# A change to a kernel

A Trainium2 kernel in Tile. Each change is traced through the code before it is run; then its result is given, and at the end why.

## The inputs

From the reference program:

~~~python
D_MODEL = 1024
BATCH = 1
SEQ = 1024
DEPTH = 2
N_A = max(1, DEPTH // 2)
N_B = DEPTH - N_A
HGRN_HEADS = 8
HGRN_DK = D_MODEL // HGRN_HEADS
HGRN_DV = D_MODEL // HGRN_HEADS
HGRN_FDIM = HGRN_HEADS * HGRN_DK
HGRN_CHUNK = 16
SB_HEADS = 8
SB_HEAD_DIM = 128
SB_DIM = SB_HEADS * SB_HEAD_DIM
SB_QBLOCK = 128
PEER_HEADS = 4
PEER_NKEYS = 128
PEER_N = PEER_NKEYS * PEER_NKEYS
PEER_DK = 256
PEER_TOPK = 16
PEER_TOKEN_BLOCK = 128
NORM_EPS = 1e-6
kernel_name = 'hgrn2_stickbreak_peer_yoco'
_drawn_inputs = setup_inputs
def setup_inputs(seed: int = 0) -> dict:
    key = jax.random.key(seed)
    ks = jax.random.split(key, 22)
    D = D_MODEL
    def nrm(k, shape, std):
        return jax.random.normal(k, shape, jnp.float32) * std
    return {
        'x': nrm(ks[0], (BATCH, SEQ, D), 1.0),
        'c': nrm(ks[1], (BATCH, D), 1.0),
        'ada_w': nrm(ks[2], (DEPTH, D, 6 * D), 0.5 * D ** -0.5),
        'ada_b': nrm(ks[3], (DEPTH, 6 * D), 0.02),
        'norm_mix_g': 1.0 + nrm(ks[4], (DEPTH, D), 0.02),
        'norm_ffn_g': 1.0 + nrm(ks[5], (DEPTH, D), 0.02),
        'hgrn_w_in': nrm(ks[6], (N_A, D, 2 * HGRN_FDIM + 2 * D), D ** -0.5),
        'hgrn_lb_logits': nrm(ks[7], (N_A + 1, HGRN_FDIM), 0.5),
        'hgrn_onorm_g': 1.0 + nrm(ks[8], (N_A, D), 0.02),
        'hgrn_w_out': nrm(ks[9], (N_A, D, D), D ** -0.5),
        'kv_ada_w': nrm(ks[10], (D, 2 * D), 0.5 * D ** -0.5),
        'kv_ada_b': nrm(ks[11], (2 * D,), 0.02),
        'kv_norm_g': 1.0 + nrm(ks[12], (D,), 0.02),
        'kv_w': nrm(ks[13], (D, 2 * SB_DIM), D ** -0.5),
        'sb_w_q': nrm(ks[14], (N_B, D, SB_DIM), D ** -0.5),
        'sb_w_out': nrm(ks[15], (N_B, SB_DIM, D), SB_DIM ** -0.5),
        'peer_w_q': nrm(ks[16], (DEPTH, D, PEER_HEADS * PEER_DK), D ** -0.5),
        'peer_subkeys': nrm(ks[17], (DEPTH, PEER_HEADS, 2, PEER_NKEYS, PEER_DK // 2), (PEER_DK // 2) ** -0.5),
        'peer_u': nrm(ks[18], (DEPTH, PEER_N, D), D ** -0.5),
        'peer_v': nrm(ks[19], (DEPTH, PEER_N, D), PEER_HEADS ** -0.5),
        'final_norm_g': 1.0 + nrm(ks[20], (D,), 0.02),
    }
def setup_inputs(seed=0):
    import zlib
    import numpy as np
    out = dict(_drawn_inputs(seed))
    spreads = {}
    factors = {'norm_mix_g': 6.387,
     'norm_ffn_g': 37.152,
     'hgrn_lb_logits': 3.934,
     'hgrn_onorm_g': 8.0,
     'kv_ada_b': 6.29,
     'kv_norm_g': 28.028,
     'final_norm_g': 8.099}
    for name, (base, spread) in spreads.items():
        noise = np.random.default_rng([zlib.crc32(name.encode()), seed]).standard_normal(out[name].shape)
        drawn = base * np.exp(spread * noise) if base else spread * noise
        out[name] = __import__('jax').numpy.asarray(drawn.astype(out[name].dtype))
    for name, factor in factors.items():
        out[name] = (out[name] * factor).astype(out[name].dtype)
    return out
~~~

## The kernel

This version passes the check below.

~~~python
import math
from contextlib import ExitStack, nullcontext
import numpy as np
import concourse.bass as bass
import concourse.tile as tile
from concourse import mybir
from concourse.masks import make_identity
from concourse._compat import with_exitstack
F32 = mybir.dt.float32
I32 = mybir.dt.int32
U32 = mybir.dt.uint32
AF = mybir.ActivationFunctionType
ALU = mybir.AluOpType
PSUM = bass.MemoryType.PSUM
DRAM = bass.MemoryType.DRAM
EPS = 1e-6
G0 = [[0, 1], [2, 3, 4], [5, 6, 7]]
G1 = [[0, 1, 2, 3], [4, 5, 6, 7]]
GH, GMAX = 3, 4
TAIL = 2
PRE = 0
FREE = 1
ULEAD, RLEAD = 200, 90
W4, SEL, RB = 2, 2, GMAX + 1
BIG = -1e30
NEG = -3.0e38
T0, PERIOD = 305.0, 207.0
W0 = [(5, 230), (250, T0 + 2 * PERIOD - 25), (T0 + 1.8 * PERIOD, T0 + 5 * PERIOD - 60)]
W1 = [(T0 + 4.7 * PERIOD, T0 + 8.2 * PERIOD), (T0 + 7.9 * PERIOD, T0 + 11.8 * PERIOD)]
@with_exitstack
def tile_model(ctx, tc, x, cin, small, ada, w_in, w_out, kvada, kvw, sbq, sbo, wq, subk, tab0, tab1, out):
    nc = tc.nc
    V, S, G, T = nc.vector, nc.scalar, nc.gpsimd, nc.tensor
    cp = ctx.enter_context(tc.tile_pool(name="cp", bufs=1))
    sp = ctx.enter_context(tc.tile_pool(name="sp", bufs=1))
    bp = ctx.enter_context(tc.tile_pool(name="bp", bufs=1))
    pp = ctx.enter_context(tc.tile_pool(name="pp", bufs=1, space=PSUM))
    dp = ctx.enter_context(tc.tile_pool(name="dp", bufs=1, space=DRAM))
    BUFS = dict(wt=4, h=8, T=2, K=2, gu=4, gv=5, hn2=2, bc=2, bg=1, gs=1, st=1)
    PBUFS = dict(ps=2, pj=2, po=1, pq=1)
    seq = [0]
    def unit(tag, shape=(128, 1024)):
        seq[0] += 1
        return bp.tile(list(shape), F32, tag=tag, name=f"{tag}_{seq[0]}", bufs=BUFS[tag])
    def ktile():
        return unit("K", (128, 11, 128 * GH))
    def group_tile(n=GMAX):
        t = unit("T", (128, 1024 * GMAX))
        spare = [t[:, 1024 * i:1024 * i + 1024] for i in range(n, GMAX)]
        return t[:, 0:1024 * n].rearrange("p (k t) -> p k t", k=8), spare
    def parts(t):
        f = t.rearrange("p a w -> p (a w)")
        return [f[:, 1024 * i:1024 * i + 1024] for i in range(4)]
    def at(t):
        tc.cur_priority = int(20 * t) + 10
    def sm(tag, shape, dt=F32, bufs=2):
        seq[0] += 1
        return sp.tile(list(shape), dt, tag=tag, name=f"{tag}_{seq[0]}", bufs=bufs)
    def bank(tag="ps"):
        seq[0] += 1
        return pp.tile([128, 512], F32, tag=tag, name=f"{tag}_{seq[0]}", bufs=PBUFS[tag])
    last = {}
    def after(key):
        return tc.issue_after(last[key]) if key in last else nullcontext()
    def load(dst, ap):
        last["load"] = nc.sync.dma_start(out=dst, in_=ap).ins
    def hold(ap, places):
        if not places:
            return wload(ap)
        t = places.pop(0)
        load(t, ap)
        return t.rearrange("p (k n) -> p k n", k=8)
    def wload(ap, tag="wt", shape=(128, 8, 128)):
        t = unit(tag, shape)
        load(t if len(shape) == 2 else t.rearrange("p k n -> p (k n)"), ap)
        return t
    crow, trow = unit("wt", (128, 1024))[0:1, :], unit("wt", (128, 1024))[0:1, :]
    nc.sync.dma_start(out=crow, in_=cin)
    sml = cp.tile([128, small.shape[1]], F32, name="sml")
    nc.sync.dma_start(out=sml, in_=small)
    adab = sml[:, 8:104]
    nmg, nfg = sml[:, 104:120], sml[:, 120:136]
    kvg, kvb = sml[:, 136:144], sml[:, 144:160]
    fin = sml[:, 184:192]
    ong, lbl = sml[:, 160:168], sml[:, 168:184]
    ident = cp.tile([128, 128], F32, name="ident")
    make_identity(nc, ident)
    anti = cp.tile([128, 128], F32, name="anti")
    G.memset(anti, 0.0)
    G.affine_select(out=anti, in_=anti, compare_op=ALU.not_equal, fill=1.0, base=-127, pattern=[[1, 128]], channel_multiplier=1)
    ones = cp.tile([128, 128], F32, name="ones")
    G.memset(ones, 1.0)
    nhalf = cp.tile([128, GH, 8], F32, name="nhalf")
    G.memset(nhalf, -0.5)
    iota16 = cp.tile([128, 16], F32, name="iota16")
    G.iota(iota16, pattern=[[1, 16]], base=0, channel_multiplier=0, allow_small_or_imprecise_dtypes=True)
    amask = cp.tile([128, 128], F32, name="amask")
    G.memset(amask, 0.0)
    G.affine_select(out=amask, in_=amask, compare_op=ALU.is_gt, fill=BIG, base=-127, pattern=[[1, 128]], channel_multiplier=1)
    start = cp.tile([128, GH * 8, 16], F32, name="start")
    G.memset(start, 0.0)
    G.memset(start[:, :, 0:1], 1.0)
    rq = cp.tile([128, 4, 4, 32], F32, name="rq")
    G.memset(rq, 0.0)
    for j in range(4):
        G.affine_select(out=rq[:, :, j, :], in_=rq[:, :, j, :], compare_op=ALU.not_equal, fill=1.0, base=0, pattern=[[-32, 4], [-1, 32]], channel_multiplier=1)
    qmask = cp.tile([128, 4], F32, name="qmask")
    delta = cp.tile([128, 32], F32, name="delta")
    G.memset(delta, 0.0)
    for j in range(4):
        G.affine_select(out=delta, in_=delta, compare_op=ALU.not_equal, fill=1.0, base=-32 * j, pattern=[[-1, 32]], channel_multiplier=1)
    V.tensor_reduce(out=qmask, in_=rq[:, :, 0, :], axis=mybir.AxisListType.X, op=ALU.add)
    def zero_where(t, pattern, base, cm, op):
        G.affine_select(out=t, in_=t, compare_op=op, fill=0.0, base=base, pattern=pattern, channel_multiplier=cm)
    mk = []
    for lvl in range(3):
        m = sm("qr", [128, 128 * GMAX], bufs=1)[:, 0:128]
        G.memset(m, 1.0)
        if lvl == 0:
            zero_where(m, [[1, 128]], 0, -1, ALU.is_ge)
            v3 = m.rearrange("p (c j) -> p c j", j=16)
            zero_where(v3, [[-16, 8], [0, 16]], 0, 1, ALU.is_ge)
        else:
            B = 16 << (lvl - 1)
            v3 = m.rearrange("p (c two j) -> p c two j", two=2, j=B)
            G.memset(v3[:, :, 0, :], 0.0)
            z = v3[:, :, 1, :]
            n = 128 // (2 * B)
            zero_where(z, [[-2 * B, n], [0, B]], 0, 1, ALU.is_ge)
            zero_where(z, [[2 * B, n], [0, B]], B - 1, -1, ALU.is_ge)
        mi = cp.tile([128, 128], I32, name=f"mk{lvl}")
        V.tensor_copy(mi, m)
        mk.append(mi)
    NSC = 2
    scTs = []
    for i in range(NSC):
        t = cp.tile([128, 128], F32, name=f"scT{i}")
        G.memset(t, 0.0)
        scTs.append(t)
    hts = [unit("h") for _ in range(8)]
    def row_bcast(col, k0, n, tag):
        ps = bank(tag)
        for k in range(n):
            T.matmul(ps[:, 128 * k:128 * k + 128], lhsT=col[:, k0 + k:k0 + k + 1].to_broadcast([128, 128]), rhs=ident, start=True, stop=True)
        return ps
    S.activation(trow, crow, AF.Tanh, scale=0.5)
    V.scalar_tensor_tensor(crow, trow, 1.0, crow, op0=ALU.add, op1=ALU.mult)
    act_c = unit("hn2")
    for half in range(2):
        c = slice(512 * half, 512 * half + 512)
        ps = bank()
        T.matmul(ps, lhsT=ones[0:1, :], rhs=crow[:, c], start=True, stop=True)
        S.activation(act_c[:, c], ps, AF.Copy, scale=0.5)
    lb = cp.tile([128, 8], F32, name="lb")
    fb = cp.tile([128, 8], F32, name="fb")
    fa = cp.tile([128, 8], F32, name="fa")
    onh = cp.tile([128, 8], F32, name="onh")
    V.tensor_sub(lb, lbl[:, 0:8], lbl[:, 8:16])
    S.activation(lb, lb, AF.Sigmoid)
    V.tensor_scalar(out=fb, in0=lb, scalar1=-0.5, scalar2=0.5, op0=ALU.mult, op1=ALU.add)
    V.tensor_scalar(out=fa, in0=lb, scalar1=0.5, scalar2=0.5, op0=ALU.mult, op1=ALU.add)
    V.tensor_scalar_mul(onh, ong, 0.5)
    modc = [cp.tile([128, 48], F32, name=f"modc{l}") for l in range(2)]
    modk = cp.tile([128, 16], F32, name="modk")
    def mod_cols(dst, src_ap, n, bias, tags):
        acc = sm("macc", [128, 16])
        for g in range(n):
            w = tags[g % len(tags)]
            w = unit(w, (128, 1024)) if isinstance(w, str) else w
            load(w, src_ap[g])
            V.scalar_tensor_tensor(w, w, 1.0, act_c, op0=ALU.mult, op1=ALU.mult, accum_out=acc[:, g:g + 1])
        V.tensor_add(dst[:, 0:n], acc[:, 0:n], bias)
    LATE = ["gv", "gv", "gu"]
    def mod(l, m, tags):
        mod_cols(modc[l][:, 8 * m:8 * m + 8], ada[l, 8 * m:8 * m + 8], 8, adab[:, 48 * l + 8 * m:48 * l + 8 * m + 8], tags)
    def fold_gain(scale, gain):
        V.scalar_tensor_tensor(scale, scale, 1.0, gain, op0=ALU.add, op1=ALU.mult)
    def mods_mix(l, tags):
        mod(l, 0, tags[:8])
        mod(l, 1, tags[-8:])
        fold_gain(modc[l][:, 8:16], nmg[:, 8 * l:8 * l + 8])
    def mods_ffn(l):
        mod(l, 2, LATE)
        mod(l, 3, LATE)
        mod(l, 4, LATE)
        fold_gain(modc[l][:, 32:40], nfg[:, 8 * l:8 * l + 8])
    def mods_out(l):
        mod(l, 5, LATE)
    def rstd_of(src, scratch, tag):
        n = len(scratch)
        ss = sm(f"ss_{tag}", [128, 2])
        for i, t in enumerate(scratch):
            S.activation(t, src[:, 1024 // n * i:1024 // n * (i + 1)], AF.Square, accum_out=ss[:, i:i + 1])
        r = sm(f"rstd_{tag}", [128, 1])
        if n == 2:
            G.tensor_tensor(out=ss[:, 0:1], in0=ss[:, 0:1], in1=ss[:, 1:2], op=ALU.add)
        G.tensor_scalar(out=r, in0=ss[:, 0:1], scalar1=1.0 / 1024, scalar2=EPS, op0=ALU.mult, op1=ALU.add)
        G.tensor_tensor(out=r, in0=r, in1=nhalf[:, 0, 0:1], op=ALU.pow)
        return r
    def normed(h, dst):
        r = rstd_of(h, [dst], "mix")
        S.activation(dst, h, AF.Copy, scale=r)
        return dst
    def normed_blocks(blocks):
        return [normed(hts[b], t) for b, t in zip(blocks, parts(ktile()))]
    def norm_T(hs, dst, scale, shift, rev=False):
        for half in range(2):
            ps = bank()
            for j in range(4):
                k = 4 * half + j
                T.matmul(ps[:, 128 * j:128 * j + 128], lhsT=hs[:, 128 * k:128 * k + 128], rhs=anti if rev else ident, start=True, stop=True)
            for j in range(4):
                k = 4 * half + j
                src = ps[:, 128 * j:128 * j + 128]
                if j % 2:
                    last["norm"] = S.activation(dst[:, k, :], src, AF.Identity, scale=scale[:, k:k + 1], bias=shift[:, k:k + 1]).ins
                else:
                    V.tensor_scalar(out=dst[:, k, :], in0=src, scalar1=scale[:, k:k + 1], scalar2=shift[:, k:k + 1], op0=ALU.mult, op1=ALU.add)
    def blk(i):
        return slice(128 * i, 128 * i + 128)
    def mix_row(l):
        g = unit("gs")
        for half in range(2):
            S.copy(g[:, 512 * half:512 * half + 512], row_bcast(modc[l], 16 + 4 * half, 4, "ps"))
        return g
    def mix_out(oT, blocks, w_ap, l, t0, t1):
        n = len(blocks)
        at(t0)
        gsb = mix_row(l)
        for half in range(2):
            at(t0 + (t1 - t0) * half / 2)
            ws = [wload(w_ap[4 * half + c]) for c in range(4)]
            for i, b in enumerate(blocks):
                at(t0 + (t1 - t0) * (half * n + i) / (2 * n))
                ps = bank()
                for c in range(4):
                    for k in range(8):
                        T.matmul(ps[:, blk(c)], lhsT=oT[:, k, blk(i)], rhs=ws[c][:, k, :], start=(k == 0), stop=(k == 7))
                V.tensor_tensor(out=ps, in0=gsb[:, 512 * half:512 * half + 512], in1=ps, op=ALU.mult)
                hh = hts[b][:, 512 * half:512 * half + 512]
                V.tensor_tensor(out=hh, in0=hh, in1=ps, op=ALU.add)
    state = unit("st", (128, 8, 128))
    G.memset(state, 0.0)
    R = {}
    sc_i = [0]
    def hgrn_group(blocks, t0, t1):
        at(t0)
        d = t1 - t0
        n = len(blocks)
        hT, _ = group_tile(n)
        for b in blocks:
            if b in G0[0]:
                load(hts[b], x[blk(b), :])
            else:
                with tc.issue_after(last["w_in"]):
                    load(hts[b], x[blk(b), :])
        with after("norm0"):
            hss = normed_blocks(blocks)
        for i, hs in enumerate(hss):
            norm_T(hs, hT[:, :, blk(i)], modc[0][:, 8:16], modc[0][:, 0:8])
        oT, spare = group_tile(n)
        last["w_in"] = last["load"]
        r8 = sm("r8", [128, GH, 8])
        for hd in range(8):
            at(t0 + 0.67 * d * hd / 8)
            hgrn_head(n, hd, hT, oT, r8, ["gv"] * PRE if blocks == G0[1] and hd == 0 else [])
            if hd == 3:
                gsb = mix_row(0)
            if hd % 4 == 3:
                norm_heads(n, hd // 4, oT, r8)
        last["w_in"] = last["load"]
        mix_route(oT, blocks, gsb, spare, t0 + 0.67 * d, t1)
    def mix_route(oT, blocks, gsb, spare, t0, t1):
        n = len(blocks)
        d = t1 - t0
        when = [t0 + d * (0.2 + 0.8 * i / n) for i in range(n)]
        at(t0)
        if 0 not in skt:
            skt[0] = bp.tile([128, 8, 128], F32, tag="skt", name="skt0", bufs=1)
            nc.sync.dma_start(out=skt[0], in_=subk[0])
        hT, spare2 = group_tile(n)
        held = spare + spare2 + parts(ktile())
        early_ws = []
        if blocks == G0[0]:
            work = [hts[7 - i] for i in range(n)]
            early_ws = hts[2:6]
        else:
            p = parts(ktile())
            work = p[:n]
            held += hts[blocks[-1] + 1:] + p[n:]
            early_ws = held[8:]
        ws = []
        def part_mix(half, i):
            b = blocks[i]
            ps = bank()
            for c in range(4):
                for k in range(8):
                    T.matmul(ps[:, blk(c)], lhsT=oT[:, k, blk(i)], rhs=ws[c][:, k, :], start=(k == 0), stop=(k == 7))
            V.tensor_tensor(out=ps, in0=gsb[:, 512 * half:512 * half + 512], in1=ps, op=ALU.mult)
            hh = hts[b][:, 512 * half:512 * half + 512]
            V.tensor_tensor(out=hh, in0=hh, in1=ps, op=ALU.add)
        early = 1 if len(held) >= 8 else n
        for half in range(2):
            at(t0)
            ws[:] = [hold(w_out[4 * half + c], early_ws if half else []) for c in range(4)]
            if half == 0:
                for i in range(n):
                    part_mix(0, i)
        for i in range(early):
            part_mix(1, i)
        wqs = []
        for j in range(8):
            at(when[0])
            wqs.append(hold(wq[0, j], held))
        last["wq"] = last["load"]
        for i, b in enumerate(blocks):
            if early <= i + 1 < n:
                at(when[i] + 0.1 * d / n)
                part_mix(1, i + 1)
            at(when[i])
            with after("norm") if i else nullcontext():
                hs = normed(hts[b], work[i])
            norm_T(hs, hT[:, :, blk(i)], modc[0][:, 32:40], modc[0][:, 24:32])
            sc = work[i].rearrange("p (j m) -> p j m", j=8)
            for j in range(8):
                ps = bank("pj")
                for k in range(8):
                    T.matmul(ps[:, 0:128], lhsT=wqs[j][:, k, :], rhs=hT[:, k, blk(i)], start=(k == 0), stop=(k == 7))
                qr = sm("qr", [128, 128 * GMAX], bufs=1)
                S.copy(qr[:, 0:128], ps[:, 0:128])
                ps = bank()
                T.matmul(ps[:, 0:128], lhsT=qr[:, 0:128], rhs=skt[0][:, j, :], start=True, stop=True)
                c = S.copy(sc[:, j], ps[:, 0:128])
                if i == 0 and j == 7:
                    norm7.append(c.ins)
                if i == 0 and j == FREE:
                    last["norm0"] = c.ins
                    norm00.append(c.ins)
            with after("best") if i else nullcontext():
                best_of(0, b, sc)
            best0.append(last["best"])
    def best_of(l, b, sc):
        eg = sm("eg", [128, 2, 64], bufs=GMAX)
        for j in range(8):
            if j % 2 == 0:
                s, ix = sm("s", [128, 2, 16]), sm("ix", [128, 2, 16], U32)
            top16(s[:, j % 2, :], ix[:, j % 2, :], sc[:, j], sc[:, j])
            if j % 2:
                pick(eg, j // 2, s, ix)
        R[l, b] = route(l, b, eg)
    def norm_heads(n, half, oT, r8):
        r = r8[:, 0:n, 4 * half:4 * half + 4]
        V.tensor_scalar(out=r, in0=r, scalar1=1.0 / 128, scalar2=EPS, op0=ALU.mult, op1=ALU.add)
        G.tensor_tensor(out=r, in0=r, in1=nhalf[:, 0:n, 0:4], op=ALU.pow)
        for i in range(n):
            ps = bank()
            for j in range(4):
                T.matmul(ps[:, blk(j)], lhsT=r8[:, i, 4 * half + j:4 * half + j + 1].to_broadcast([128, 128]), rhs=ident, start=True, stop=True)
            o = oT[:, 4 * half:4 * half + 4, blk(i)]
            last["tail"] = V.tensor_tensor(out=o, in0=o, in1=ps.rearrange("p (a t) -> p a t", a=4), op=ALU.mult).ins
    def hgrn_head(n, hd, hT, oT, r8, tags):
        W = 128 * n
        kt = ktile()
        q1, q2, q3, q0, k0, P, kd, k1, vv, k2, k3 = (kt[:, i, 0:W] for i in range(11))
        thq, thf, thg = q1, q2, q3
        fg, kk, kT = k0, k1, P
        gt = oT[:, hd, 0:W]
        sq = k2
        for m in range(4):
            w = wload(w_in[hd, m], tags[m] if m < len(tags) else "wt")
            ps = bank("pj")
            pw = ps[:, 0:W]
            if m != 2:
                for k in range(8):
                    T.matmul(pw, lhsT=w[:, k, :], rhs=hT[:, k, 0:W], start=(k == 0), stop=(k == 7))
            else:
                for i in range(n):
                    for k in range(8):
                        T.matmul(ps[:, blk(i)], lhsT=hT[:, k, blk(i)], rhs=w[:, k, :], start=(k == 0), stop=(k == 7))
            if m == 0:
                S.activation(thf, pw, AF.Tanh, scale=0.5)
                S.activation(fg, thf, AF.Identity, scale=fb[:, hd:hd + 1], bias=fa[:, hd:hd + 1])
                V.tensor_scalar_max(fg, fg, lb[:, hd:hd + 1])
                S.activation(kk, fg, AF.Copy, scale=-0.5, bias=0.5)
                V.tensor_tensor_scan(out=P, data0=start[:, 0:8 * n].rearrange("p c j -> p (c j)"), data1=fg, initial=1.0, op0=ALU.max, op1=ALU.mult)
                V.reciprocal(out=kd, in_=P)
                V.tensor_tensor(out=kd, in0=kd, in1=kk, op=ALU.mult)
            elif m == 1:
                S.activation(thq, pw, AF.Tanh, scale=0.5)
                V.scalar_tensor_tensor(q0, thq, 1.0, pw, op0=ALU.add, op1=ALU.mult)
                V.tensor_tensor(out=q0, in0=q0, in1=P, op=ALU.mult)
            elif m == 2:
                S.copy(vv, pw)
            else:
                S.activation(thg, pw, AF.Tanh, scale=0.5)
                V.scalar_tensor_tensor(gt, thg, 1.0, pw, op0=ALU.add, op1=ALU.mult)
        F = sm("F", [128, 6, GH * 8], bufs=1)
        L32, L64, L128 = sm("L32", [128, GH * 4]), sm("L64", [128, GH * 2]), sm("L128", [128, GH])
        Pc = P.rearrange("p (c two j) -> p c two j", two=2, j=16)
        Le, Lo = Pc[:, :, 0, 15], Pc[:, :, 1, 15]
        a32, a64 = (t.rearrange("p (c two) -> p c two", two=2)[:, 0:m] for t, m in ((L32, 2 * n), (L64, n)))
        G.tensor_tensor(out=L32[:, 0:4 * n], in0=Le, in1=Lo, op=ALU.mult)
        G.tensor_tensor(out=L64[:, 0:2 * n], in0=a32[:, :, 0], in1=a32[:, :, 1], op=ALU.mult)
        G.tensor_tensor(out=L128[:, 0:n], in0=a64[:, :, 0], in1=a64[:, :, 1], op=ALU.mult)
        def fac(i, a):
            return F[:, i, 0:8 * n].rearrange("p (m a c) -> p m a c", a=2, c=a)
        f1, g1, f2, g2, f3, g3 = fac(0, 1), fac(3, 1), fac(1, 2), fac(4, 2), fac(2, 4), fac(5, 4)
        f1w, g1w, f2w, g2w = fac(0, 2), fac(3, 2), fac(1, 4), fac(4, 4)
        G.memset(f1[:, :, 0, 0], 1.0)
        G.tensor_copy(f1[:, :, 1, 0], Le)
        G.tensor_copy(g1[:, :, 0, 0], L32[:, 0:4 * n])
        G.tensor_copy(g1[:, :, 1, 0], Lo)
        for t, tw, g, gw, L, m, c in ((f2, f1w, g2, g1w, a32, 2 * n, 2), (f3, f2w, g3, g2w, a64, n, 4)):
            G.tensor_copy(t[:, :, 0, :], tw[:, :, 0, :])
            G.tensor_tensor(out=t[:, :, 1, :], in0=tw[:, :, 1, :], in1=L[:, :, 0:1].to_broadcast([128, m, c]), op=ALU.mult)
            G.tensor_copy(g[:, :, 1, :], gw[:, :, 1, :])
            G.tensor_tensor(out=g[:, :, 0, :], in0=gw[:, :, 0, :], in1=L[:, :, 1:2].to_broadcast([128, m, c]), op=ALU.mult)
        def scaled(eng, o, i, f):
            r = "p (c j) -> p c j"
            eng.tensor_tensor(out=o.rearrange(r, j=16), in0=i.rearrange(r, j=16), in1=f.to_broadcast([128, 8 * n, 16]), op=ALU.mult)
        scaled(V, k0, kd, P.rearrange("p (c j) -> p c j", j=16)[:, :, 15:16])
        scaled(G, q1, q0, F[:, 0, 0:8 * n, None])
        scaled(G, k1, kd, F[:, 3, 0:8 * n, None])
        scaled(G, q2, q0, F[:, 1, 0:8 * n, None])
        scaled(G, k2, kd, F[:, 4, 0:8 * n, None])
        scaled(G, q3, q0, F[:, 2, 0:8 * n, None])
        scaled(G, k3, kd, F[:, 5, 0:8 * n, None])
        pk = bank()
        for i in range(n):
            T.transpose(pk[:, blk(i)], k3[:, blk(i)], ident)
        S.copy(kT, pk[:, 0:W])
        hp = bank("po")
        po, pss = hp[:, 0:384], hp[:, 384:384 + GH]
        for i in range(n):
            c = blk(i)
            c0 = slice(128 * i, 128 * i + 64)
            c1 = slice(128 * i + 64, 128 * i + 128)
            ps = bank()
            T.matmul(ps[:, 0:128], lhsT=kd[:, c], rhs=q0[:, c], start=True, stop=True)
            T.matmul(ps[:, 128:256], lhsT=k0[:, c], rhs=q0[:, c], start=True, stop=True)
            T.matmul(ps[:, 256:384], lhsT=k1[:, c], rhs=q1[:, c], start=True, stop=True)
            T.matmul(ps[0:64, 384:448], lhsT=k2[:, c0], rhs=q2[:, c1], start=True, stop=True)
            sT = scTs[sc_i[0] % NSC]
            sc_i[0] += 1
            for lvl in range(3):
                V.copy_predicated(sT, mk[lvl], ps[:, 128 * lvl:128 * lvl + 128])
            S.copy(sT[0:64, 64:128], ps[0:64, 384:448])
            T.matmul(po[:, c], lhsT=vv[:, c], rhs=sT, start=True, stop=False)
            T.matmul(po[:, c], lhsT=state[:, hd, :], rhs=q3[:, c], start=False, stop=True)
            pst = bank()[:, 0:128]
            T.matmul(pst, lhsT=kT[:, c], rhs=vv[:, c], start=True, stop=True)
            V.scalar_tensor_tensor(state[:, hd, :], state[:, hd, :], L128[:, i:i + 1], pst, op0=ALU.mult, op1=ALU.add)
        S.activation(sq, po[:, 0:W], AF.Square)
        V.scalar_tensor_tensor(oT[:, hd, 0:W], po[:, 0:W], onh[:, hd:hd + 1], gt, op0=ALU.mult, op1=ALU.mult)
        for i in range(n):
            T.matmul(pss[:, i:i + 1], lhsT=sq[:, blk(i)], rhs=ones[:, 0:1], start=True, stop=True)
        V.tensor_copy(r8[:, 0:n, hd], pss[:, 0:n])
    skt, norm00, norm7, best0 = {}, [], [], []
    def route_group(l, blocks, t0, t1):
        at(t0)
        n = len(blocks)
        if l not in skt:
            skt[l] = bp.tile([128, 8, 128], F32, tag="skt", name=f"skt{l}", bufs=1)
            nc.sync.dma_start(out=skt[l], in_=subk[l])
        hT, _ = group_tile()
        for i, hs in enumerate(normed_blocks(blocks)):
            norm_T(hs, hT[:, :, blk(i)], modc[l][:, 32:40], modc[l][:, 24:32])
        t = ktile().rearrange("p a w -> p (a w)")
        sc = [t[:, 1024 * i:1024 * i + 1024].rearrange("p (j m) -> p j m", j=8) for i in range(n)]
        for j in range(8):
            at(t0 + 0.4 * (t1 - t0) * j / 8)
            w = wload(wq[l, j])
            ps = bank("pj")
            for k in range(8):
                T.matmul(ps[:, 0:128 * n], lhsT=w[:, k, :], rhs=hT[:, k, 0:128 * n], start=(k == 0), stop=(k == 7))
            qr = sm("qr", [128, 128 * GMAX], bufs=1)
            S.copy(qr[:, 0:128 * n], ps[:, 0:128 * n])
            ps = bank()
            for i in range(n):
                T.matmul(ps[:, blk(i)], lhsT=qr[:, blk(i)], rhs=skt[l][:, j, :], start=True, stop=True)
            for i in range(n):
                S.copy(sc[i][:, j], ps[:, blk(i)])
        for i, b in enumerate(blocks):
            at(t0 + (t1 - t0) * (0.1 + 0.9 * i / n))
            best_of(l, b, sc[i])
    def top16(val, idx, src, work):
        V.max(out=val[:, 0:8], in_=src)
        V.max_index(out=idx[:, 0:8], in_max=val[:, 0:8], in_values=src)
        V.match_replace(out=work, in_to_replace=val[:, 0:8], in_values=src, imm_value=NEG)
        V.max(out=val[:, 8:16], in_=work)
        V.max_index(out=idx[:, 8:16], in_max=val[:, 8:16], in_values=work)
    def pick(eg, h, s, ix):
        cand = sm("cand", [128, 16, 16], bufs=1)
        V.tensor_tensor(out=cand, in0=s[:, 0, :, None].to_broadcast([128, 16, 16]), in1=s[:, 1, None, :].to_broadcast([128, 16, 16]), op=ALU.add)
        src = cand.rearrange("p a b -> p (a b)")
        flat = sm("flat", [128, 16], U32)
        top16(eg[:, 1, 16 * h:16 * h + 16], flat, src, src)
        ixf, hlf = sm("ixf", [128, 2, 16]), sm("hlf", [128, 2, 16])
        V.tensor_copy(ixf, ix)
        hl = sm("hl", [128, 2, 16], U32)
        V.tensor_scalar(out=hl[:, 0], in0=flat, scalar1=4, op0=ALU.logical_shift_right, scalar2=None)
        V.tensor_scalar(out=hl[:, 1], in0=flat, scalar1=15, op0=ALU.bitwise_and, scalar2=None)
        V.tensor_copy(hlf, hl)
        oh = sm("oh", [128, 2, 16, 16], bufs=1)
        V.tensor_tensor(out=oh, in0=hlf[:, :, :, None].to_broadcast([128, 2, 16, 16]), in1=iota16[:, None, None, :].to_broadcast([128, 2, 16, 16]), op=ALU.is_equal)
        V.tensor_tensor(out=oh, in0=oh, in1=ixf[:, :, None, :].to_broadcast([128, 2, 16, 16]), op=ALU.mult)
        e12 = sm("e12", [128, 2, 16])
        V.tensor_reduce(out=e12, in_=oh, axis=mybir.AxisListType.X, op=ALU.add)
        last["best"] = V.scalar_tensor_tensor(eg[:, 0, 16 * h:16 * h + 16], e12[:, 0], 128.0, e12[:, 1], op0=ALU.mult, op1=ALU.add).ins
    def route(l, b, eg):
        best = eg[:, 1, :].rearrange("p (h k) -> p h k", h=4)
        eu = sm("eu", [128, 4, 16], I32, bufs=RB)
        ids = eg[:, 0, :].rearrange("p (h k) -> p h k", h=4)
        if l + b == 0:
            for j in range(4):
                V.tensor_copy(eu[:, j], ids[:, j])
        else:
            V.tensor_copy(eu, ids)
        mx = sm("mx", [128, 4])
        V.tensor_copy(mx, best[:, :, 0])
        V.tensor_tensor(out=best, in0=best, in1=mx[:, :, None].to_broadcast([128, 4, 16]), op=ALU.subtract)
        S.activation(best, best, AF.Exp)
        sm4 = sm("sm4", [128, 4])
        V.tensor_reduce(out=sm4, in_=best, axis=mybir.AxisListType.X, op=ALU.add)
        V.reciprocal(out=sm4, in_=sm4)
        V.tensor_tensor(out=best, in0=best, in1=sm4[:, :, None].to_broadcast([128, 4, 16]), op=ALU.mult)
        return eg, eu, best
    def spread(l, b):
        eg = R[l, b][0]
        ps = bank("pq")
        for q in range(4):
            T.matmul(ps[:, 64 * q:64 * q + 64], lhsT=rq[:, q].rearrange("t j u -> t (j u)"), rhs=eg[:, 0, :], start=True, stop=True)
        ev = sm("ev", [128, 4, 16], I32)
        p4 = ps[:, 0:256].rearrange("p (q h i) -> p q h i", q=4, h=4)
        for j in range(4):
            r = slice(32 * j, 32 * j + 32)
            V.tensor_copy(ev[r], p4[r, :, j, :])
        return ev
    hn2s, bcs, gates, w4s, finrow = {}, {}, {}, {}, []
    def full_row(col, tag):
        t = unit(tag)
        for k in (0, 4):
            S.copy(t[:, 128 * k:128 * k + 512], row_bcast(col, k, 4, "pq"))
        return t
    def peer_rows(l):
        bcs[l] = []
        for c in (32, 24):
            bcs[l].append(full_row(modc[l][:, c:c + 8], "bc"))
    def peer_input(l, b):
        h = hts[b]
        hn2 = unit("hn2")
        r = rstd_of(h, [hn2], "ffn")
        if l + b:
            V.scalar_tensor_tensor(hn2, h, r, bcs[l][0], op0=ALU.mult, op1=ALU.mult)
        else:
            S.activation(hn2, h, AF.Copy, scale=r)
            G.tensor_tensor(out=hn2, in0=hn2, in1=bcs[l][0], op=ALU.mult)
        (V if l + b else G).tensor_tensor(out=hn2, in0=hn2, in1=bcs[l][1], op=ALU.add)
        hn2s[l, b] = hn2
    def peer_u(l, b, i, order=0):
        n = 8 * l + b
        eg, eu, best = R[l, b]
        u_tab = tab0[0] if l == 0 else tab1[0]
        hn2 = hn2s[l, b]
        c0, nc_ = (0, 16) if order else (i, 4)
        if order:
            hids = [sm("hid", [128, 4, 4], bufs=4) for _ in range(4)]
            seq_u = [(k, j) for j in range(4) for k in range(16)]
        else:
            hids = [sm("hid", [128, 4, 4], bufs=4)]
            seq_u = [(k, j) for k in range(i, i + 4) for j in range(4)]
        for m, (k, j) in enumerate(seq_u):
            at(T0 + PERIOD * (n + (c0 + m / 4) / 16) - ULEAD)
            u = unit("gu")
            G.indirect_dma_start(out=u, out_offset=None, in_=u_tab, in_offset=bass.IndirectOffsetOnAxis(ap=eu[:, j, k:k + 1], axis=0))
            hid = hids[(k - c0) // 4]
            V.scalar_tensor_tensor(u, u, 1.0, hn2, op0=ALU.mult, op1=ALU.mult, accum_out=hid[:, k % 4, j:j + 1])
        for c, hid in enumerate(hids):
            i = c0 + 4 * c
            wt = sm("w", [128, 4, 4], bufs=2)
            S.activation(wt, hid, AF.Gelu)
            w4 = sm("w4", [128, 4, 4, 4], bufs=W4)
            V.tensor_tensor(out=wt, in0=wt, in1=best[:, :, i:i + 4].rearrange("p j i -> p i j"), op=ALU.mult)
            V.tensor_tensor(out=w4, in0=wt.rearrange("p i j -> p j i")[:, :, :, None].to_broadcast([128, 4, 4, 4]), in1=qmask[:, None, None, :].to_broadcast([128, 4, 4, 4]), op=ALU.mult)
            w4s[l, b, i] = w4
    def peer_sel(l, b, i):
        w4 = w4s.pop((l, b, i))
        ps = bank("pq")
        for j in range(4):
            T.matmul(ps[32 * j:32 * j + 32, 0:16], lhsT=delta, rhs=w4[:, j].rearrange("p i q -> p (i q)"), start=True, stop=True)
        sel = sm("sel", [128, 16, 32], bufs=SEL)
        V.tensor_tensor(out=sel, in0=delta[:, None, :].to_broadcast([128, 16, 32]), in1=ps[:, 0:16, None].to_broadcast([128, 16, 32]), op=ALU.mult)
        return sel
    vas = {}
    def peer_v(l, b, i0):
        n = 8 * l + b
        v_tab = tab0[1] if l == 0 else tab1[1]
        if i0 == 0:
            at(T0 + PERIOD * n)
            vas[1] = spread(l, b)
            vas[0] = pp.tile([128, 1024], F32, tag="va", name=f"va_{l}_{b}", bufs=1)
        va, ev = vas[0], vas[1]
        at(T0 + PERIOD * (n + i0 / 16))
        sel = peer_sel(l, b, i0)
        for i in range(i0, i0 + 4):
            at(T0 + PERIOD * (n + i / 16))
            vs = []
            for q in range(4):
                v = unit("gv" if n < 15 or i % 2 == 0 else "gu")
                G.indirect_dma_start(out=v, out_offset=None, in_=v_tab, in_offset=bass.IndirectOffsetOnAxis(ap=ev[:, q, i:i + 1], axis=0))
                vs.append(v)
            for q0 in (0, 2):
                for half in range(2):
                    for q in (q0, q0 + 1):
                        T.matmul(va[32 * q:32 * q + 32, 512 * half:512 * half + 512], lhsT=sel[:, 4 * (i - i0) + q, :], rhs=vs[q][:, 512 * half:512 * half + 512], start=(i == 0), stop=(i == 15))
        if i0 < 12:
            return
        at(T0 + PERIOD * (n + 1))
        if b == 0:
            gates[l] = full_row(modc[l][:, 40:48], "bg")
        h = hts[b]
        for half in range(2):
            c = slice(512 * half, 512 * half + 512)
            V.tensor_tensor(out=va[:, c], in0=gates[l][:, c], in1=va[:, c], op=ALU.mult)
            V.tensor_tensor(out=h[:, c], in0=h[:, c], in1=va[:, c], op=ALU.add)
        if l == 1:
            r = rstd_of(h, [va], "out")
            V.scalar_tensor_tensor(h, h, r, finrow[0], op0=ALU.mult, op1=ALU.mult)
            nc.sync.dma_start(out=out[blk(b), :], in_=h)
    def peer_start(l, b):
        at(T0 + PERIOD * (8 * l + b) - ULEAD - RLEAD)
        if l > b:
            peer_rows(l)
        if l == b == 1:
            finrow.append(full_row(fin, "st"))
        peer_input(l, b)
    kD = dp.tile([8, 128, 8, 128], F32, name="kD")
    vD = dp.tile([8, 128, 8, 128], F32, name="vD")
    def attn_group(blocks, t0, t1):
        at(t0)
        d = t1 - t0
        n = len(blocks)
        W = 128 * n
        r0 = 7 - blocks[-1]
        old = slice(r0 + n, 8)
        hs = normed_blocks(blocks)
        hT, _ = group_tile()
        for i in range(n):
            norm_T(hs[i], hT[:, :, blk(i)], modc[1][:, 8:16], modc[1][:, 0:8])
        qT, _ = group_tile()
        for j in range(8):
            at(t0 + d * (0.02 + 0.09 * j / 8))
            w = wload(sbq[j])
            ps = bank("pj")
            for k in range(8):
                T.matmul(ps[:, 0:W], lhsT=w[:, k, :], rhs=hT[:, k, 0:W], start=(k == 0), stop=(k == 7))
            S.copy(qT[:, j, 0:W], ps[:, 0:W])
        hT, _ = group_tile()
        for i in range(n):
            norm_T(hs[i], hT[:, :, blk(n - 1 - i)], modk[:, 8:16], modk[:, 0:8], rev=True)
        for hd in range(8):
            at(t0 + d * (0.12 + 0.58 * hd / 8))
            kt = ktile()
            kh, vh, th, st = parts(kt)
            kh, vh = (t.rearrange("p (a t) -> p a t", a=8) for t in (kh, vh))
            for j, t, spill in ((hd, kh, kD), (8 + hd, vh, vD)):
                w = wload(kvw[j])
                if blocks[0] > 0:
                    nc.sync.dma_start(out=t[:, old, :], in_=spill[hd, :, old, :])
                ps = bank("pj")
                if j < 8:
                    for k in range(8):
                        T.matmul(ps[:, 0:W], lhsT=w[:, k, :], rhs=hT[:, k, 0:W], start=(k == 0), stop=(k == 7))
                else:
                    for i in range(n):
                        for k in range(8):
                            T.matmul(ps[:, blk(i)], lhsT=hT[:, k, blk(i)], rhs=w[:, k, :], start=(k == 0), stop=(k == 7))
                S.copy(t[:, r0:r0 + n, :], ps[:, 0:W].rearrange("p (i t) -> p i t", i=n))
                if blocks[-1] < 7:
                    nc.sync.dma_start(out=spill[hd, :, r0:r0 + n, :], in_=t[:, r0:r0 + n, :])
            for i, b in enumerate(blocks):
                attn_head(b, qT[:, hd, blk(i)], kh, vh, th, st)
        mix_out(qT, blocks, sbo, 1, t0 + 0.7 * d, t0 + 0.8 * d)
        route_group(1, blocks, t0 + 0.8 * d, t1)
    def attn_head(b, qT, kh, vh, th, st):
        n = b + 1
        L = 128 * n
        for h0 in range(0, n, 4):
            m = min(4, n - h0)
            ps = bank("pj")
            i0 = 7 - b + h0
            o = ps[:, 0:128 * m]
            T.matmul(o, lhsT=qT, rhs=kh[:, i0:i0 + m, :].rearrange("p a t -> p (a t)"), start=True, stop=(h0 > 0))
            if h0 == 0:
                T.matmul(ps[:, 0:128], lhsT=ident, rhs=amask, start=False, stop=True)
            S.activation(th[:, 128 * h0:128 * (h0 + m)], o, AF.Tanh, scale=0.5 / math.sqrt(128.0))
        V.memset(st[:, 0:1], 1.0)
        V.tensor_scalar(out=st[:, 1:L], in0=th[:, 0:L - 1], scalar1=-0.5, scalar2=0.5, op0=ALU.mult, op1=ALU.add)
        V.tensor_tensor_scan(out=st[:, 1:L], data0=st[:, 1:L], data1=ones[:, 0:1].to_broadcast([128, L - 1]), initial=1.0, op0=ALU.mult, op1=ALU.mult)
        V.scalar_tensor_tensor(th[:, :L], th[:, :L], 1.0, st[:, :L], op0=ALU.add, op1=ALU.mult)
        po = bank("po")
        for h0 in range(0, n, 4):
            m = min(4, n - h0)
            ps = bank()
            for j in range(m):
                T.transpose(ps[:, blk(j)], th[:, blk(h0 + j)], ident)
            S.copy(st[:, 128 * h0:128 * (h0 + m)], ps[:, 0:128 * m])
        for j in range(n):
            T.matmul(po[:, 0:128], lhsT=vh[:, 7 - b + j, :], rhs=st[:, blk(j)], start=(j == 0), stop=(j == n - 1))
        S.activation(qT, po[:, 0:128], AF.Copy, scale=0.5)
    def late_mods():
        mods_out(0)
        mod_cols(modk, kvada, 16, kvb, LATE)
        fold_gain(modk[:, 8:16], kvg)
        mods_mix(1, LATE)
        mod(1, 2, LATE)
        for m in range(3, 6 - TAIL):
            mod(1, m, LATE)
    def tail_mods():
        with after("tail"), after("wq"):
            for m in range(6 - TAIL, 6):
                mod(1, m, LATE)
            fold_gain(modc[1][:, 32:40], nfg[:, 8:16])
    at(0)
    mods_mix(0, ["gv"] * 5 + ["gu"] * 3 + hts[2:] + parts(ktile())[:2])
    at(30)
    mods_ffn(0)
    at(120)
    peer_rows(0)
    at(60)
    late_mods()
    for grp, w in zip(G0, W0):
        hgrn_group(grp, *w)
        if grp is G0[0]:
            at(240)
            tail_mods()
    order = [(l, b) for l in range(2) for b in range(8)]
    with tc.issue_after(norm00[0]):
        peer_start(*order[0])
    peer_u(*order[0], 0, 1)
    with tc.issue_after(norm7[0]), tc.issue_after(best0[0]):
        peer_start(*order[1])
    for n, (l, b) in enumerate(order):
        for i in range(0, 16, 4):
            peer_v(l, b, i)
            if n < 15:
                peer_u(*order[n + 1], i)
            if i == 12 and n < 14:
                peer_start(*order[n + 2])
        for grp, w in zip(G1, W1):
            if l == 0 and grp[-1] == b:
                attn_group(grp, *w)
def chunked(w):
    k, n = w.shape
    return w.reshape(8, 128, n // 128, 128).transpose(2, 1, 0, 3).reshape(n // 128, 128, 1024)
def chunked_cols(w):
    k, n = w.shape
    return w.T.reshape(n // 128, 128, 1024)
def cols(v):
    return v.reshape(-1, 128).T
def layout(x, c, ada_w, ada_b, norm_mix_g, norm_ffn_g, hgrn_w_in, hgrn_lb_logits, hgrn_onorm_g, hgrn_w_out,
           kv_ada_w, kv_ada_b, kv_norm_g, kv_w, sb_w_q, sb_w_out, peer_w_q, peer_subkeys, peer_u, peer_v, final_norm_g):
    small = np.concatenate([cols(c), cols(ada_b), cols(norm_mix_g), cols(norm_ffn_g), cols(kv_norm_g), cols(kv_ada_b),
                            cols(hgrn_onorm_g), cols(hgrn_lb_logits), cols(final_norm_g)], axis=1)
    win = chunked(hgrn_w_in[0]).reshape(4, 8, 128, 1024)[[1, 0, 2, 3]].transpose(1, 0, 2, 3)
    return [
        x.reshape(1024, 1024), c, small, np.stack([chunked_cols(ada_w[0]), chunked_cols(ada_w[1])]), win, chunked(hgrn_w_out[0]),
        chunked_cols(kv_ada_w), chunked(kv_w), chunked(sb_w_q[0]), chunked(sb_w_out[0]),
        np.stack([chunked(peer_w_q[0]), chunked(peer_w_q[1])]),
        peer_subkeys.transpose(0, 4, 1, 2, 3).reshape(2, 128, 8, 128),
        (peer_u[0], peer_v[0]), (peer_u[1], peer_v[1]),
    ]
_NAMES = ["x", "c", "small", "ada", "w_in", "w_out", "kvada", "kvw", "sbq", "sbo", "wq", "subk", "tab0", "tab1"]
def build(nc, arrs):
    import concourse.tile as _tile
    feed, args = {}, []
    def put(name, a):
        a = np.ascontiguousarray(a)
        feed[f"in_{name}_dram"] = a
        return nc.dram_tensor(f"in_{name}_dram", a.shape, mybir.dt.from_np(a.dtype), kind="ExternalInput").ap()
    for name, a in zip(_NAMES, arrs):
        if isinstance(a, tuple):
            args.append(tuple(put(f"{name}{i}", p) for i, p in enumerate(a)))
        else:
            args.append(put(name, a))
    args.append(nc.dram_tensor("out_0_dram", (1024, 1024), F32, kind="ExternalOutput").ap())
    with _tile.TileContext(nc, schedule_with_timeline_sim=True) as tc:
        tile_model(tc, *args)
    return feed
def kernel(**inputs):
    import concourse.bacc as _bacc
    from concourse.bass_utils import run_bass_kernel_spmd as _run
    arrs = layout(**{k: np.asarray(v) for k, v in inputs.items()})
    nc = _bacc.Bacc("TRN2", target_bir_lowering=False, num_devices=1)
    feed = build(nc, arrs)
    r = _run(nc, [feed], core_ids=[0])
    return r.results[0]["out_0_dram"].reshape(1, 1024, 1024)
~~~

## The check

Each version is built for the chip and then run in the instruction-level simulator with its race detector on. The run must end, and the outputs must be finite and agree with the reference within bounds. A version can fail by a data race, a semaphore race, a deadlock, NaN or inf, wrong values, a read of memory that it has not written, or a refusal by the build. The simulator fills memory that was never written with NaN and refuses most reads of bytes that still belong to an earlier tile. Tile gives a tile its slot at its first write; tiles of one tag take their slots in the order in which the code first writes them, while other ready work may be reordered; a deadlock over slots is found when the kernel is built. The race detector takes semaphore waits and drains, with what follows from them, as order. Queue order serves between TensorE's matmuls and transposes, except in the row-tile case below; on another engine it does not order a compute instruction's write after an earlier compute instruction's read, whatever the distance. It also counts as data races, when nothing orders them, two engines on one PSUM bank and 32-partition quadrant, reads included; two matmuls from different row tiles of one tiling mode into one bank and quadrant; and two Pool instructions in which different Q7 cores both read or both write the same 16 partitions, the cores being counted from each operand's start partition. A wait on an engine's compute instruction covers its earlier compute instructions. Most reads of SBUF or PSUM bytes last written under another tensor's name are refused, padding included.

## Change 1, to the kernel above

~~~diff
--- before.py
+++ after.py
@@ -36,7 +36,7 @@
     bp = ctx.enter_context(tc.tile_pool(name="bp", bufs=1))
     pp = ctx.enter_context(tc.tile_pool(name="pp", bufs=1, space=PSUM))
     dp = ctx.enter_context(tc.tile_pool(name="dp", bufs=1, space=DRAM))
-    BUFS = dict(wt=4, h=8, T=2, K=2, gu=4, gv=5, hn2=2, bc=2, bg=1, gs=1, st=1)
+    BUFS = dict(wt=4, h=8, T=2, K=2, gu=4, gv=5, hn2=2, bc=2, gs=1, st=1, vp=1)
     PBUFS = dict(ps=2, pj=2, po=1, pq=1)
     seq = [0]
     def unit(tag, shape=(128, 1024)):
@@ -100,16 +100,12 @@
     start = cp.tile([128, GH * 8, 16], F32, name="start")
     G.memset(start, 0.0)
     G.memset(start[:, :, 0:1], 1.0)
-    rq = cp.tile([128, 4, 4, 32], F32, name="rq")
-    G.memset(rq, 0.0)
-    for j in range(4):
-        G.affine_select(out=rq[:, :, j, :], in_=rq[:, :, j, :], compare_op=ALU.not_equal, fill=1.0, base=0, pattern=[[-32, 4], [-1, 32]], channel_multiplier=1)
     qmask = cp.tile([128, 4], F32, name="qmask")
     delta = cp.tile([128, 32], F32, name="delta")
     G.memset(delta, 0.0)
     for j in range(4):
         G.affine_select(out=delta, in_=delta, compare_op=ALU.not_equal, fill=1.0, base=-32 * j, pattern=[[-1, 32]], channel_multiplier=1)
-    V.tensor_reduce(out=qmask, in_=rq[:, :, 0, :], axis=mybir.AxisListType.X, op=ALU.add)
+    V.tensor_reduce(out=qmask, in_=ident.rearrange("t (q u) -> t q u", q=4), axis=mybir.AxisListType.X, op=ALU.add)
     def zero_where(t, pattern, base, cm, op):
         G.affine_select(out=t, in_=t, compare_op=op, fill=0.0, base=base, pattern=pattern, channel_multiplier=cm)
     mk = []
@@ -501,7 +497,7 @@
         V.tensor_scalar(out=hl[:, 0], in0=flat, scalar1=4, op0=ALU.logical_shift_right, scalar2=None)
         V.tensor_scalar(out=hl[:, 1], in0=flat, scalar1=15, op0=ALU.bitwise_and, scalar2=None)
         V.tensor_copy(hlf, hl)
-        oh = sm("oh", [128, 2, 16, 16], bufs=1)
+        oh = sm("oh", [128, 512], bufs=1).rearrange("p (a b c) -> p a b c", a=2, b=16)
         V.tensor_tensor(out=oh, in0=hlf[:, :, :, None].to_broadcast([128, 2, 16, 16]), in1=iota16[:, None, None, :].to_broadcast([128, 2, 16, 16]), op=ALU.is_equal)
         V.tensor_tensor(out=oh, in0=oh, in1=ixf[:, :, None, :].to_broadcast([128, 2, 16, 16]), op=ALU.mult)
         e12 = sm("e12", [128, 2, 16])
@@ -529,18 +525,24 @@
         eg = R[l, b][0]
         ps = bank("pq")
         for q in range(4):
-            T.matmul(ps[:, 64 * q:64 * q + 64], lhsT=rq[:, q].rearrange("t j u -> t (j u)"), rhs=eg[:, 0, :], start=True, stop=True)
+            for j in range(4):
+                T.matmul(ps[32 * j:32 * j + 32, 16 * q:16 * q + 16], lhsT=ident[:, 32 * q:32 * q + 32], rhs=eg[:, 0, 16 * j:16 * j + 16], start=True, stop=True)
         ev = sm("ev", [128, 4, 16], I32)
-        p4 = ps[:, 0:256].rearrange("p (q h i) -> p q h i", q=4, h=4)
-        for j in range(4):
-            r = slice(32 * j, 32 * j + 32)
-            V.tensor_copy(ev[r], p4[r, :, j, :])
+        V.tensor_copy(ev, ps[:, 0:64].rearrange("p (q i) -> p q i", q=4))
         return ev
     hn2s, bcs, gates, w4s, finrow = {}, {}, {}, {}, []
     def full_row(col, tag):
         t = unit(tag)
         for k in (0, 4):
             S.copy(t[:, 128 * k:128 * k + 512], row_bcast(col, k, 4, "pq"))
+        return t
+    def quarter_rows(col):
+        t = sm("bg", [128, 256], bufs=1)
+        for k in (0, 4):
+            ps = row_bcast(col, k, 4, "pq")
+            for c in (k // 2, k // 2 + 1):
+                p = slice(32 * c, 32 * c + 32)
+                S.copy(t[p, :], ps[p, 256 * (c % 2):256 * (c % 2) + 256])
         return t
     def peer_rows(l):
         bcs[l] = []
@@ -609,22 +611,29 @@
                 v = unit("gv" if n < 15 or i % 2 == 0 else "gu")
                 G.indirect_dma_start(out=v, out_offset=None, in_=v_tab, in_offset=bass.IndirectOffsetOnAxis(ap=ev[:, q, i:i + 1], axis=0))
                 vs.append(v)
-            for q0 in (0, 2):
-                for half in range(2):
-                    for q in (q0, q0 + 1):
-                        T.matmul(va[32 * q:32 * q + 32, 512 * half:512 * half + 512], lhsT=sel[:, 4 * (i - i0) + q, :], rhs=vs[q][:, 512 * half:512 * half + 512], start=(i == 0), stop=(i == 15))
+            for q in range(4):
+                for c in range(4):
+                    T.matmul(va[32 * c:32 * c + 32, 256 * q:256 * q + 256], lhsT=sel[:, 4 * (i - i0) + q, :], rhs=vs[q][:, 256 * c:256 * c + 256], start=(i == 0 and q % 2 == 0), stop=(i == 15), skip_group_check=True)
         if i0 < 12:
             return
         at(T0 + PERIOD * (n + 1))
         if b == 0:
-            gates[l] = full_row(modc[l][:, 40:48], "bg")
+            gates[l] = quarter_rows(modc[l][:, 40:48])
         h = hts[b]
+        prod = unit("vp")
         for half in range(2):
             c = slice(512 * half, 512 * half + 512)
-            V.tensor_tensor(out=va[:, c], in0=gates[l][:, c], in1=va[:, c], op=ALU.mult)
-            V.tensor_tensor(out=h[:, c], in0=h[:, c], in1=va[:, c], op=ALU.add)
+            r = "p (q m) -> p q m"
+            V.tensor_tensor(out=prod[:, c].rearrange(r, q=2), in0=gates[l][:, None, :].to_broadcast([128, 2, 256]), in1=va[:, c].rearrange(r, q=2), op=ALU.mult)
+        for half in range(2):
+            rows = sm("oh", [128, 512], bufs=1)
+            for c in (2 * half, 2 * half + 1):
+                for q in range(4):
+                    S.copy(rows[32 * q:32 * q + 32, 256 * (c % 2):256 * (c % 2) + 256], prod[32 * c:32 * c + 32, 256 * q:256 * q + 256])
+            hh = h[:, 512 * half:512 * half + 512]
+            V.tensor_tensor(out=hh, in0=hh, in1=rows, op=ALU.add)
         if l == 1:
-            r = rstd_of(h, [va], "out")
+            r = rstd_of(h, [prod], "out")
             V.scalar_tensor_tensor(h, h, r, finrow[0], op0=ALU.mult, op1=ALU.mult)
             nc.sync.dma_start(out=out[blk(b), :], in_=h)
     def peer_start(l, b):
~~~

### Trace

1. The hunks, in order.
- BUFS: tag `bg` (1 slot) leaves pool `bp`, tag `vp` (1 slot, [128,1024] fp32) enters.
- `rq` [128,4,4,32] and its memset and selects are removed; `qmask` is reduced from `ident`.
- `oh` becomes a [128,512] tile viewed as [128,2,16,16].
- `spread`: 16 matmuls into the `pq` bank, output partitions 32j, columns 16q; one copy into `ev`.
- `quarter_rows`: new `sp` tile `bg` [128,256], four ScalarE copies from `pq`.
- `peer_v` matmuls: `va` (two banks) now holds column chunk c on partitions 32c, token group q on columns 256q; `start` only for i == 0 and even q.
- Epilogue: `prod` (`vp`), `rows` under tag `oh`, 16 ScalarE copies across quadrants, `rstd_of` scratch moves to `prod`.

2. Space, per partition. `bp`: minus 4096 (`bg`), plus 4096 (`vp`). `cp`: minus 4·4·32·4 = 2048 (`rq`). `sp`: plus 256·4 = 1024 (`bg`); `oh` stays 2048. Net minus 1024 bytes. PSUM stays at ps 2 + pj 2 + po 1 + pq 1 + va 2 = 8 banks.

3. `qmask`. Old: `rq[p,a,0,u]` = 1 where p − 32a − u = 0, summed over u gives 1 when p//32 = a. New: sum over u of `ident[p,32q+u]` gives the same. `make_identity(nc, ident)` comes earlier in the code, and Tile places the wait. No other reader of `rq` remains once `spread` is rewritten.

4. `spread`. Old: out[32j+u, 64q+n] = eg[32q+u, 0, n], and `ev[32j+u,q,i]` took n = 16j+i. New: `lhsT=ident[:, 32*q:32*q+32]` selects token 32q+u, `rhs=eg[:, 0, 16*j:16*j+16]`, so ps[32j+u, 16q+i] = eg[32q+u, 0, 16j+i]. For q=3, j=2: partitions 64–95, columns 48–63, ids 32–47 of tokens 96–127. Values match. Does `start=True` on all 16 lose data? The Trainium skill, "PSUM — Partial Sum Buffer", states that the first-matmul flag clears bits, not data, and nothing accumulates here. All 128 × 64 elements read by the copy are written. Both operands start at partition 0 with 128 rows, so these are column tiles of one row tile, ordered by the TensorE queue.

5. The accumulation into `va`. Bank 0 is columns 0–511 (q = 0, 1), bank 1 columns 512–1023 (q = 2, 3); each output is 256 columns inside one bank. Can one group's start clear another's partial sum?
- i=0, q=0, c=0..3: start set; clears bank 0 on quadrant c, writes columns 0–255.
- i=0, q=1: no start; bits of columns 256–511 are clear, so it overwrites.
- i=0, q=2: start set; clears bank 1 only. q=3 overwrites columns 768–1023.
- i=1..15: no start, all bits set, accumulation; stop at i=15.
The same page gives this idiom: the flag only on the first matmul issued in a bank × quadrant, with disjoint columns. Its condition is that q=0 executes before q=1. The two write disjoint bytes, so a data dependency does not order them directly. Inputs: `vs[0]` is gathered before `vs[1]`, into slots of one tag that are first written in code order, and all 16 matmuls follow one `at(...)` in code order. Gather completion order is not issue order, yet the TensorE stream is fixed at build time, and the bank-level overlap tracking of Tile keeps same-bank matmuls in queue order. `skip_group_check=True` is a builder argument whose definition is not printed. A swap would lose one of 16 terms for one token group; the code gives no path to it.

6. Values in `va`. out[32c+u, 256q+m] = Σ_p sel[p,4(i−i0)+q,u]·vs[q][p,256c+m]: token 32q+u, feature 256c+m. The old form had the same `lhsT` and the same sum, with token on partitions.

7. `quarter_rows`. k=0: bank columns 0–511 hold features 0–511 on every partition; c=0 copies columns 0–255 to partitions 0–31, c=1 columns 256–511 to partitions 32–63. k=4: features 512–1023; c=2 takes columns 0–255 (features 512–767), c=3 columns 256–511 (768–1023). So t[32c+u, m] = gate[256c+m], all 128 × 256 written. Source and destination partitions are equal. The second `pq` bank waits on copies that need only the `bg` slot, which for l=1 is freed by the product of (0,7), earlier in program order.

8. `prod`. half 0 covers q = 0, 1, half 1 q = 2, 3; shapes [128,2,256] on all three operands; one PSUM input, one SBUF input broadcast along a free dim. prod[32c+u, 256q+m] = gate[256c+m]·va. Both halves are written before any copy reads them. VectorE reads a bank after its stop matmuls through the ordinary read-after-write wait.

9. The copies into `rows`. rows[32q+u, 256(c%2)+m] = prod[32c+u, 256q+m] = token 32q+u, feature 256c+m; with c = 2·half + (c%2) this is feature 512·half + column. Half 1, c=3, q=0: source partitions 96–127, columns 0–255; destination partitions 0–31, columns 256–511; features 768–1023 of tokens 0–31. Eight copies fill all of [128,512]. Is the partition shift legal? Each operand is 32 partitions starting at 0, 32, 64 or 96, taken through dim 0. The Trainium skill, "SBUF — State Buffer", describes each operand as carrying its own start address with one channel count per instruction, which this fits. ScalarE has one input here, so the VectorE rule on two SBUF inputs in different quadrants does not arise; the add reads `hh` and `rows`, both from partition 0.

10. Deadlock over the single `oh` slot. Code order of the tag: picks of layer 0 blocks 0–7 (32 tiles), `rows` of (0,0)..(0,3), picks of `attn_group` G1[0], `rows` of (0,4)..(0,7), picks of G1[1], `rows` of layer 1. So `rows` of (0,0) waits for the last pick of block (0,7). Does that pick need anything freed only after `rows` of (0,0)? It needs an `eg` slot (bufs 4) and earlier blocks need `eu` slots (bufs 5).
- `eg` 7 takes the slot of `eg` 3, released after `peer_u(0,3)` and `spread(0,3)`.
- `spread(0,3)` needs the `pq` bank after all `peer_sel` of block 2, each followed by `sel` (bufs 2) and an `ev` slot (bufs 2).
- `sel` of (0,2) at i0=8 needs `sel` at i0=0 released, read by matmuls into `va` of block 2.
- `va` has one slot: block 2 needs `va` of block 1 released, by its product into `prod` 1.
- `prod` 1 needs the one `vp` slot, released when the copies of block 0 into `rows` have run.
- Those copies need `oh`, held behind the picks of block 7.
The chain closes: pick(0,7) → `eg` 3 → `spread(0,3)` → `pq` after `peer_sel(0,2,12)`; `peer_sel(0,2,8)`'s bank is released only by writing its `sel` → matmuls into `va` 2 → `prod` 1 → `rows` (0,0) → pick(0,7). In the old code `va` was released by adds into `h` with no `oh` tile involved.

11. Remaining places. `rstd_of(h, [prod], "out")` writes `prod` after the copies, a write-after-read that Tile guards with a semaphore. The removed blocks carried no waits that others relied on.

12. Forecast. Values, shapes and space check out in steps 2–9. The cycle in step 10 rests on slot counts and first-write order of tags `oh`, `eg`, `pq`, `sel`, `va`, `vp`, so it holds on every schedule and should be found at build as a deadlock. A refusal of the new keyword or the shifted copies would come earlier but has no support in the printed lines.

Verdict before the run: it deadlocks (chance of passing: 7 in 100).

### Result

The version deadlocked.

~~~text
DeadlockException: Deadlock detected!
Tile gv_1692_9601 (needed by I-9604, InstDMACopy from kernel.py::612) is waiting for a slot of tag 'gv' of pool 'bp' (bufs=5); all of that tag's slots are held by gv_1687_9565, gv_1688_9569, gv_1689_9573, gv_1690_9577, gv_1691_9597.
Tile vp_1658_9421 (needed by I-9422, InstTensorTensor from kernel.py::627) is waiting for a slot of tag 'vp' of pool 'bp' (bufs=1); all of that tag's slots are held by vp_1502_8486.
Tile va_0_2_9557 (needed by I-9581, InstMatmult from kernel.py::616) is waiting for a slot of tag 'va' of pool 'pp' (bufs=1); all of that tag's slots are held by va_0_1_8622.
Tile sel_1760_10005 (needed by I-10006, InstTensorTensor from kernel.py::594) is waiting for a slot of tag 'sel' of pool 'sp' (bufs=2); all of that tag's slots are held by sel_1686_9563, sel_1723_9784.
Tile pq_1796_10221 (needed by I-10222, InstMatmult from kernel.py::592) is waiting for a slot of tag 'pq' of pool 'pp' (bufs=1); all of that tag's slots are held by pq_1759_10000.
Tile w4_1758_9997 (needed by I-9999, InstTensorTensor from kernel.py::586) is waiting for a slot of tag 'w4' of pool 'sp' (bufs=2); all of that tag's slots are held by w4_1679_9527, w4_1721_9776.
Tile w_1834_10460 (needed by I-10461, InstActivation from kernel.py::583) is waiting for a slot of tag 'w' of pool 'sp' (bufs=2); all of that tag's slots are held by w_1757_9995, w_1794_10216.
Tile hid_1973_11314 (needed by I-11319, InstTensorScalarPtr from kernel.py::579) is waiting for a slot of tag 'hid' of pool 'sp' (bufs=4); all of that tag's slots are held by hid_1817_10379, hid_1859_10628, hid_1896_10849, hid_1933_11070.
Tile gu_1978_11335 (needed by I-11338, InstDMACopy from kernel.py::577) is waiting for a slot of tag 'gu' of pool 'bp' (bufs=4); all of that tag's slots are held by gu_1974_11315, gu_1975_11320, gu_1976_11325, gu_1977_11330.
[cut]
~~~

## Trying a fix

Step 10 found this cycle: `vp_1658_9421` waits for `vp_1502_8486`, and `va_0_2_9557` for `va_0_1_8622`. `rows` needs its own tag. A 2048-byte slot would overfill SBUF, so 256-column quarters serve.

~~~diff
--- before.py
+++ after.py
@@ -626,10 +626,9 @@
             r = "p (q m) -> p q m"
             V.tensor_tensor(out=prod[:, c].rearrange(r, q=2), in0=gates[l][:, None, :].to_broadcast([128, 2, 256]), in1=va[:, c].rearrange(r, q=2), op=ALU.mult)
-        for half in range(2):
-            rows = sm("oh", [128, 512], bufs=1)
-            for c in (2 * half, 2 * half + 1):
-                for q in range(4):
-                    S.copy(rows[32 * q:32 * q + 32, 256 * (c % 2):256 * (c % 2) + 256], prod[32 * c:32 * c + 32, 256 * q:256 * q + 256])
-            hh = h[:, 512 * half:512 * half + 512]
+        for c in range(4):
+            rows = sm("rows", [128, 256], bufs=1)
+            for q in range(4):
+                S.copy(rows[32 * q:32 * q + 32, :], prod[32 * c:32 * c + 32, 256 * q:256 * q + 256])
+            hh = h[:, 256 * c:256 * c + 256]
             V.tensor_tensor(out=hh, in0=hh, in1=rows, op=ALU.add)
         if l == 1:
~~~

Only epilogues write tag `rows`, and each quarter is released by its own add, so `prod` and `va` no longer wait for later picks. The four quarters fill `h` once. Counted per partition, the pools go from 211456 to 212480 bytes, the total before the change, against about 208 KiB usable. Remaining risks are the cross-quadrant copies and the order of q=0 and q=1 in bank 0 and of q=2 and q=3 in bank 1, which the deadlock kept from running. Chance of passing: 83 in 100.

The patched version passed the check.

The run confirms that the deadlock goes once `rows` has a tag of its own; it was in the simulator, not on a chip. The byte totals are a count: the run shows that 256-column quarters fit, not that a 2048-byte slot would not. The `oh` link is not in the printed message, though the code order supports it. The patch cures the fault, and gives up the 1024 bytes saved and `rows` of half a row.

## Why change 1 failed

The check's rule decides the case: tiles of one tag are first written in the order in which the code writes them. A borrowed tag thus makes a new tile wait for every earlier user, however unrelated its work is. Before the change, `pick` was the one user of `oh`, and in layer 0 `va` was released by direct adds into `h`, which needed no slot. The cycle lies in the slot order itself.

On a chip. The build stops while the instructions are being ordered, so no program exists and nothing reaches a chip.

The trace in hindsight. The forecast was right. Step 10 decided it, and the message confirms its `pq`, `sel`, `va` and `vp` links; its `oh` and `eg` links follow from the code.

The `w4` and `w` lines show a second path holding `eg` 3, through `peer_u`'s read of `best`, which step 10 named but did not follow.

Step 5 rested on the unprinted `skip_group_check` and on Tile keeping q=0 before q=1, although Tile does not order two TensorE accesses to one bank beyond queue order. The patched version keeps those lines and the cross-quadrant copies of step 9. The build therefore accepts them and the simulator's values agree with the reference; on a chip they are not run.

To carry over. When a new tile borrows an existing tag, list that tag's tiles in code order. Check whether an earlier one can be written, or its slot released, only after work that waits on the new tile, for instance through the slots of other tags.
